# A change to a kernel

A Trainium2 kernel in raw Bass. Each change is traced through the code before it is run; then its result is given, and at the end why.

## The inputs

From the reference program:

~~~python
D_MODEL = 1024
BATCH = 1
SEQ = 256
DEPTH = 2
HEAD_DIM = 64
S5_WIDTH = D_MODEL // 4
S5_GROUP = 16
S5_GROUPS = S5_WIDTH // S5_GROUP
S5_STATE = 64
MOBA_WIDTH = 3 * D_MODEL // 8
MOBA_HEADS = MOBA_WIDTH // HEAD_DIM
GDN_WIDTH = 3 * D_MODEL // 8
GDN_HEADS = GDN_WIDTH // HEAD_DIM
MIX_WIDTH = S5_WIDTH + MOBA_WIDTH + GDN_WIDTH
IN_SIZES = (S5_WIDTH, MOBA_WIDTH, MOBA_WIDTH, MOBA_WIDTH,
            GDN_WIDTH, GDN_WIDTH, GDN_WIDTH, GDN_WIDTH, GDN_HEADS, GDN_HEADS)
IN_COLS = sum(IN_SIZES)
MOBA_BLOCK = 256
MOBA_TOPK = 3
MOBA_QBLOCK = 32
GDN_CHUNK = 64
CONV_WIDTH = 4
D_FF = 7 * D_MODEL // 2
N_EXPERTS = 8
TOP_K = 2
N_DENSE = (DEPTH + 1) // 2
N_MOE = DEPTH // 2
DEEPNORM_ALPHA = (2 * DEPTH) ** 0.25
DEEPNORM_BETA = (8 * DEPTH) ** -0.25
LN_EPS = 1e-5
RMS_EPS = 1e-6
kernel_name = "hymba_s5_moba_gdn_deepnorm_moe"
F32 = jnp.float32
~~~

The reference program's inputs, by name, type and shape:

~~~text
x: float32 [1, 256, 1024]
w_in: float32 [2, 1024, 2956]
w_out: float32 [2, 1024, 1024]
s5_lam_re: float32 [2, 16, 64]
s5_lam_im: float32 [2, 16, 64]
s5_log_dt: float32 [2, 16]
s5_b_re: float32 [2, 16, 64, 16]
s5_b_im: float32 [2, 16, 64, 16]
s5_c_re: float32 [2, 16, 16, 64]
s5_c_im: float32 [2, 16, 16, 64]
s5_d: float32 [2, 16, 16]
s5_glu_w: float32 [2, 256, 256]
s5_glu_b: float32 [2, 256]
gdn_conv_w: float32 [2, 4, 1152]
gdn_a_log: float32 [2, 6]
gdn_dt_bias: float32 [2, 6]
gdn_norm_w: float32 [2, 64]
ln1_g: float32 [2, 1024]
ln1_b: float32 [2, 1024]
ln2_g: float32 [2, 1024]
ln2_b: float32 [2, 1024]
ffn_w_gate: float32 [1, 1024, 3584]
ffn_w_up: float32 [1, 1024, 3584]
ffn_w_down: float32 [1, 3584, 1024]
moe_router: float32 [1, 1024, 8]
moe_w_gate: float32 [1, 8, 1024, 3584]
moe_w_up: float32 [1, 8, 1024, 3584]
moe_w_down: float32 [1, 8, 3584, 1024]
~~~

## The kernel

This version passes the check below. Parts that the changes do not touch are left out, as marked.

~~~python
from contextlib import ExitStack
import numpy as np
import concourse.bass as bass
from concourse import mybir
ALU = mybir.AluOpType
ACT = mybir.ActivationFunctionType
F32 = mybir.dt.float32
F32R = mybir.dt.float32r
I32 = mybir.dt.int32
AX_X = mybir.AxisListType.X
P = 128
D = 1024
T = 256
L = 2
NB = T // P
KT = D // P
S5W, MBW, GDW = 256, 384, 384
HD = 64
NH = 6
CH = 64
NC = T // CH
ST = 8
FF = 3584
FC = FF // 512
NE = 8
ALPHA = float((2 * L) ** 0.25)
SCALE = HD ** -0.5
NEG = -1.0e30
C_U, C_Q, C_K, C_V = 0, 256, 640, 1024
C_G, C_Z = 1408, 2560
IN_COLS = 2956
ZAB = IN_COLS - C_Z
WIN = [(0, 512), (512, 512), (1024, 384), (1408, 512), (1920, 512), (2432, 524)]
SLOT = KT * 524
SLOTS = 4
PIECE = 2048
RAWS, PARTS = 7, 3
SEQ = [(w, 0, p) for w in "GU" for p in range(2)]
# ... lines 39 to 41 left out
AT = {key: r for r, key in enumerate(SEQ)}
NP = len(SEQ)
# ... lines 44 to 46 left out
CO = {n: 128 * i for i, n in enumerate(_names)}
C_REV = 128 * len(_names)
C_EPS6, C_EPS5, C_HPI, C_ONE = C_REV + 8, C_REV + 9, C_REV + 10, C_REV + 11
CW = C_REV + 12
# ... lines 51 to 53 left out
    same = (a // CH) == (b // CH)
    c = np.zeros((P, CW), np.float32)
    def put(name, v):
        c[:, CO[name]:CO[name] + P] = v
# ... lines 58 to 73 left out
PO, PW = {}, 0
# ... lines 75 to 78 left out
A_XT, A_SLOTS = 0, KT * T
A_ZS = A_SLOTS + SLOTS * SLOT
A_ZF = A_ZS + 12544
A_PHASE = A_ZF + 9248
ARENA = A_PHASE + 2 * ST * T
A_RAW = A_SLOTS
A_XS = A_RAW + RAWS * PIECE
A_HI = A_XS + 2 * D * NB
A_LO = A_HI + PARTS * PIECE
A_HT = A_LO + PARTS * PIECE
A_SG = A_HT + 4096
A_H = A_SG + 1024
A_PK = A_H + 1024
assert A_H + 1024 <= A_PHASE
O_BP, O_CP, O_M, O_S = 0, 2304, 4352, 8448
O_PT = 0
O_DT, O_U, O_T, O_A, O_MM, O_LA = 0, 1536, 3072, 4608, 6144, 9216
O_SQ, O_RN, O_TG = 4608, 6144, 7680
O_SIG = 12032
O_QKV, O_Z = 0, 2304
O_UT, O_QKM, O_MV, O_CIN, O_Y, O_GW = 3072, 3584, 5120, 5888, 8224, 8736
O_KV, O_KG, O_KD, O_UP, O_WT, O_VP, O_O, O_ST = 3072, 4608, 5376, 6144, 6912, 7680, 8448, 3072
def build(nc, x_in, w_in, w_out, consts, params, s5_b, glu_w, ln, wg, wu, wd, mg, mu, md, out):
    ctx = ExitStack()
    with ctx:
        def sb(name, cols, dt=F32):
            return ctx.enter_context(nc.sbuf_tensor(name, [P, cols], dt))
        sems = {}
        def sem(name):
            sems[name] = ctx.enter_context(nc.semaphore(name))
            return sems[name]
        arena = sb("arena", ARENA)
        arena_at = nc.sbuf_base - 4 * ARENA
        def parts(name, at, cols):
            return nc.alloc_sbuf_tensor_at(name, [P, cols], F32R, offset=arena_at + 4 * at)
        x = sb("x", NB * D)[:, :].rearrange("p (b d) -> p b d", b=NB)
        xT = arena[:, A_XT:A_XT + KT * T].rearrange("p (k t) -> p k t", k=KT)
        cst = sb("cst", CW)
        par = sb("par", PW)
        score_rows = sb("score_rows", NH * 3 * P)
        lnrow = score_rows[:, 0:2 * D].rearrange("p (g d) -> p g d", g=2)
        phase = arena[:, A_PHASE:A_PHASE + 2 * ST * T]
        s5s = sb("s5s", 24 * L * ST)
        small = sb("small", 256)
        count_i = sb("count_i", 2, I32)
        pos = sb("pos", 2 * 17)[:, :].rearrange("p (b e) -> p b e", b=2)
        comb = sb("comb", 2 * 17)[:, :].rearrange("p (b e) -> p b e", b=2)
        rt = sb("rt", 160)
        ps = ctx.enter_context(nc.psum_tensor("ps", [P, 8, 512], F32))
        def C(name, rows=slice(0, P)):
            return cst[rows, CO[name]:CO[name] + P]
        ident = C("ident")
        def slot(s):
            return arena[:, A_SLOTS + s * SLOT:A_SLOTS + (s + 1) * SLOT]
        def zs(o, n):
            return arena[:, A_ZS + o:A_ZS + o + n]
        def zf(o, n):
            return arena[:, A_ZF + o:A_ZF + o + n]
        cos_t = phase[:, 0:ST * T].rearrange("p (j t) -> p j t", j=ST)
        sin_t = phase[:, ST * T:2 * ST * T].rearrange("p (j t) -> p j t", j=ST)
        b_pad = zs(O_BP, 2048).rearrange("p (j r s) -> p j r s", j=ST, r=2)
        c_pad = zs(O_CP, 2048).rearrange("p (j r f) -> p j r f", j=ST, r=2)
        mt = [zs(O_M + 1024 * i, 1024) for i in range(4)]
        states = [zs(O_S + 2048 * r, 2048).rearrange("p (j t) -> p j t", j=ST) for r in range(2)]
        uT = zf(O_UT, 512).rearrange("p (f t) -> p f t", f=2)
        gw = zf(O_GW, 512).rearrange("p (k n) -> p k n", k=2)
        ys = zf(O_Y, 512).rearrange("p (f t) -> p f t", f=2)
        sig = zs(O_SIG, 512).rearrange("p (f t) -> p f t", f=2)
        qkm = zf(O_QKM, 1536).rearrange("p (t n) -> p t n", t=6)
        mv = zf(O_MV, 768).rearrange("p (b n) -> p b n", b=2)
        sc = score_rows[:, :].rearrange("p (h n) -> p h n", h=NH)
        pT = zs(O_PT, 2304).rearrange("p (h n) -> p h n", h=NH)
        qkv = zf(O_QKV, 2304).rearrange("p (c t) -> p c t", c=9)
        zt = zf(O_Z, 768).rearrange("p (b n) -> p b n", b=2)
        cin = zf(O_CIN, 9 * 259).rearrange("p (c t) -> p c t", c=9)
        sq = zs(O_SQ, 1536).rearrange("p (c t) -> p c t", c=6)
        rn = zs(O_RN, 1536).rearrange("p (c t) -> p c t", c=6)
        def by_pair(o):
            return zs(o, 1536).rearrange("p (i c) -> p i c", i=12)
        tg, dt_, U, Tm, A = by_pair(O_TG), by_pair(O_DT), by_pair(O_U), by_pair(O_T), by_pair(O_A)
        M = [by_pair(O_MM), by_pair(O_MM + 1536)]
        LA = zs(O_LA, 3072).rearrange("p (i w c) -> p i w c", i=12, w=2)
        kv = zf(O_KV, 1536).rearrange("p (w b n) -> p w b n", w=2, b=2)
        kg = zf(O_KG, 768).rearrange("p (b n) -> p b n", b=2)
        kd = zf(O_KD, 768).rearrange("p (b n) -> p b n", b=2)
        up = zf(O_UP, 768).rearrange("p (b n) -> p b n", b=2)
        wT = zf(O_WT, 768).rearrange("p (j t) -> p j t", j=3)
        vp = zf(O_VP, 768).rearrange("p (b n) -> p b n", b=2)
        o = zf(O_O, 768).rearrange("p (b n) -> p b n", b=2)
        S = zf(O_ST, 384).rearrange("p (j e) -> p j e", j=3)
        osq = up
        raw = [arena[:, A_RAW + PIECE * i:A_RAW + PIECE * (i + 1)] for i in range(RAWS)]
        hi = [parts(f"hi{i}", A_HI + PIECE * i, PIECE) for i in range(PARTS)]
        lo = [parts(f"lo{i}", A_LO + PIECE * i, PIECE) for i in range(PARTS)]
        xs = [parts(f"xs{i}", A_XS + NB * D * i, NB * D) for i in range(2)]
        xs_x = [t[:, :].rearrange("p (k t) -> p k t", k=KT) for t in xs]
        hT_d = [[parts(f"hTd{i}{q}", A_HT + 2048 * i + 1024 * q, 1024) for q in range(2)] for i in range(2)]
        hT_e = [[parts(f"hTe{i}{q}", A_HT + 1024 * i + 512 * q, 512) for q in range(2)] for i in range(2)]
        ye = [parts(f"ye{q}", A_HT + 2048 + 1024 * q, 1024) for q in range(2)]
        xg = [parts(f"xg{q}", A_XT + D * q, D) for q in range(2)]
        sg = arena[:, A_SG:A_SG + 1024]
        hh = arena[:, A_H:A_H + 1024]
        pick = parts("pick", A_PK, T)[:, :].rearrange("p (b s) -> p b s", b=2)
        pickT = parts("pickT", A_PK + T, T)
        def sm(a, n):
            return small[:, a:a + n]
        ab = sm(0, 24).rearrange("p (b c) -> p b c", b=2)
        xx, l1, beta, g_i, gsum = sm(24, 12), sm(36, 12), sm(48, 12), sm(60, 12), sm(72, 48)
        eg, ekl, eS, ngc, rsum, rinv = sm(120, 12), sm(132, 12), sm(144, 24), sm(168, 12), sm(180, 12), sm(192, 12)
        nmax, ss = sm(204, 12), sm(216, 12)
        stats, mvar, rstd = sm(228, 12), sm(240, 2), sm(242, 1)
        nA = sm(244, 12)
        std = sb("std", 4)
        ctmp = zs(2048, T)
        gbh = sb("gbh", 4)
        def by_bh(t):
            return t.rearrange("p (r j b) -> p b j r", r=2, j=3)
        slot_loaded = [sem(f"slot_loaded_{s}") for s in range(SLOTS)]
        raw_loaded = [sem(f"raw_loaded_{s}") for s in range(RAWS)]
        hi_ready, lo_ready, piece_used = sem("hi_ready"), sem("lo_ready"), sem("piece_used")
        wo_used = sem("wo_used")
        x_loaded, cst_loaded, par_loaded, b_loaded, glu_loaded, ln_loaded = (
            sem(n) for n in ("x_loaded", "cst_loaded", "par_loaded", "b_loaded", "glu_loaded", "ln_loaded"))
        ident_loaded, tail_loaded = sem("ident_loaded"), sem("tail_loaded")
        x_ready, xt_psum, xt_act, xt_dve = (sem(n) for n in ("x_ready", "xt_psum", "xt_act", "xt_dve"))
        proj_psum, proj_evac = sem("proj_psum"), sem("proj_evac")
        s5_step, s5_reduced, s5_sines = sem("s5_step"), sem("s5_reduced"), sem("s5_sines")
        phase_ready, c_ready = sem("phase_ready"), sem("c_ready")
        s5_params = sem("s5_params")
        bu_psum, bu_used, states_ready = sem("bu_psum"), sem("bu_used"), sem("states_ready")
        y_psum, y_sum, y_gelu, glu_psum, glu_sig = (sem(n) for n in ("y_psum", "y_sum", "y_gelu", "glu_psum",
                                                                      "glu_sig"))
        glu_bias = sem("glu_bias")
        sc_psum, sc_evac, sc_max, sc_exp, sc_norm = (sem(n) for n in ("sc_psum", "sc_evac", "sc_max", "sc_exp",
                                                                       "sc_norm"))
        pt_psum, pt_evac, pv_psum, pv_evac = (sem(n) for n in ("pt_psum", "pt_evac", "pv_psum", "pv_evac"))
        conv_done, silu_done, sq_done = sem("conv_done"), sem("silu_done"), sem("sq_done")
        nrm_psum, nrm_ln, nrm_ready, qk_ready = (sem(n) for n in ("nrm_psum", "nrm_ln", "nrm_ready", "qk_ready"))
        turned_back, turned, conv_v = sem("turned_back"), sem("turned"), sem("conv_v")
        m0_ready = sem("m0_ready")
        gate_in, gate_ln, gate_tanh, g_ready, tg_ready = (sem(n) for n in ("gate_in", "gate_ln", "gate_tanh",
                                                                            "g_ready", "tg_ready"))
        nA_exp = sem("nA_exp")
        gs_psum, gs_evac, gs_dve, gs_exp, kd_ready = (sem(n) for n in ("gs_psum", "gs_evac", "gs_dve", "gs_exp",
# ... lines 223 to 244 left out
        dve_step, act_step, pool_step = sem("dve_step"), sem("act_step"), sem("pool_step")
        def at(i, each, n):
            return n if i is None else i * each + (each + n)
        def blocks_of(i):
            return NB if i is None else 1
        AFTER_H = [AT["G", 1, 0]] + [AT["D", j - 1, 0] for j in range(1, FC)]
        def h_bank(i, j):
            return 6 if i is not None else 4 if j else 0
        class Order:
            def __init__(self, eng, s):
                self.eng, self.s, self.n = eng, s, 0
            def __call__(self, ins):
                ins.then_inc(self.s, 1)
                self.n += 1
            def wait(self):
                if self.n:
                    self.eng.wait_ge(self.s, self.n)
            def then(self, ins):
                self(ins)
                self.wait()
        def in_chunk(l, c):
            c0, n = WIN[c]
            return w_in[l].rearrange("(k p) n -> p k n", p=P)[:, :, c0:c0 + n], KT * n
        def tall(w, j):
            return w.rearrange("(k p) n -> p k n", p=P)[:, 4 * j:4 * (j + 1), :]
        def piece(wg_, wu_, wd_, r):
            w, j, p = SEQ[r]
            if w == "D":
                return wd_.rearrange("(k p) n -> p k n", p=P)[:, 4 * j + 2 * p:4 * j + 2 * p + 2, :]
            return (wg_ if w == "G" else wu_).rearrange("(k p) f -> p k f", p=P)[:, 4 * p:4 * p + 4,
                                                                                 512 * j:512 * (j + 1)]
        def tiles_of(t, r):
            return t[:, 0:PIECE].rearrange("p (k n) -> p k n", k=2 if SEQ[r][0] == "D" else 4)
        def slot_wide(s, n=512):
            return slot(s)[:, 0:KT * n].rearrange("p (k n) -> p k n", k=KT)
        def slot_tall(s):
            return slot(s)[:, 0:4096].rearrange("p (k n) -> p k n", k=4)
# ... lines 282 to 284 left out
            def load_mixer(l):
                for c in range(8):
                    if c >= SLOTS:
                        sp.wait_ge(proj_psum, 13 * l + (2, 4, 6, 8)[c - SLOTS])
                    elif l and c < 3:
                        sp.wait_ge(lo_ready, (NP - 4, NP - 2, NP)[c])
                    elif l:
                        sp.wait_ge(piece_used, AT["U", FC - 1, 1] + 1)
                    dst, src = (slot_wide(c % SLOTS, WIN[c][1]), in_chunk(l, c)[0]) if c < 6 else \
                        (slot_tall(c % SLOTS), tall(w_out[l], c - 6))
                    sp.dma_start(dst, src).then_inc(slot_loaded[c % SLOTS], 16)
            def first_pieces(l, *w):
                for r in range(RAWS):
                    if r < 4:
                        sp.wait_ge(proj_psum, 13 * l + (10, 10, 13, 13)[r])
                    elif r < 6:
                        sp.wait_ge(wo_used, l + 1)
                    else:
                        sp.wait_ge(res_psum, 4 * (l + 1))
                    sp.dma_start(tiles_of(raw[r], r), piece(*w, r)).then_inc(raw_loaded[r], 16)
            def expert_weights(e):
                return [w[0, bass.ds(e, 1)].rearrange("one a b -> (one a) b") for w in (mg, mu, md)]
            def next_piece(i, r, *w):
                if r != RAWS + 1:
                    sp.wait_ge(lo_ready, at(i, NP, r - RAWS + 1 + (r == RAWS)))
                sp.dma_start(tiles_of(raw[r % RAWS], r % NP), piece(*w, r % NP)).then_inc(raw_loaded[r % RAWS], 16)
            def stream(first):
                with sp.Fori(first, first + NE - 1) as i:
                    own, following = expert_weights(i - first), expert_weights(i - (first - 1))
                    for r in range(RAWS, NP + RAWS):
                        next_piece(i, r, *(own if r < NP else following))
                for r in range(RAWS, NP):
                    next_piece(first + NE - 1, r, *expert_weights(NE - 1))
# ... lines 318 to 374 left out
        def turn_forward(eng, step, t):
            tt = eng.tensor_tensor
            cs = cos_t[:, 4 * t:4 * t + 4, :].rearrange("p j t -> p (j t)")
            sn = sin_t[:, 4 * t:4 * t + 4, :].rearrange("p j t -> p (j t)")
            out_s = [states[r][:, 4 * t:4 * t + 4, :].rearrange("p j t -> p (j t)") for r in range(2)]
            step(tt(mt[0], mt[1], cs, ALU.mult))
            step.then(tt(mt[2], mt[3], sn, ALU.mult))
            step.then(tt(out_s[0], mt[0], mt[2], ALU.subtract))
            step(tt(mt[0], mt[3], cs, ALU.mult))
            step.then(tt(mt[2], mt[1], sn, ALU.mult))
            return tt(out_s[1], mt[0], mt[2], ALU.add)
        @block.gpsimd
        def _(pool):
            step = Order(pool, pool_step)
            pool.dma_start(cst[:, C_REV:CW], consts[:, C_REV:CW]).then_inc(tail_loaded, 16)
            pool.dma_start(par[:, :], params).then_inc(par_loaded, 16)
            pool.wait_ge(slot_loaded[0], 16)
            pool.dma_start(cst[:, P:C_REV], consts[:, P:C_REV]).then_inc(cst_loaded, 16)
            pool.dma_start(b_pad, s5_b[0]).then_inc(b_loaded, 16)
            pool.dma_start(gw, glu_w[0]).then_inc(glu_loaded, 16)
            for l in range(L):
                if l:
                    pool.wait_ge(piece_used, NP)
                    pool.dma_start(b_pad, s5_b[1]).then_inc(b_loaded, 16)
                    pool.dma_start(gw, glu_w[1]).then_inc(glu_loaded, 16)
                pool.wait_ge(turned_back, l + 1)
                pool.wait_ge(phase_ready, l + 1)
                turn_forward(pool, step, 0).then_inc(turned, 1)
                cw = par[:, PO["conv"] + 36 * l:PO["conv"] + 36 * (l + 1)].rearrange("p (c w) -> p c w", c=9)
                for c in range(6, 9):
                    pool.wait_ge(proj_evac, 13 * l + 7 + c // 2)
                    for w in range(4):
                        cb = cw[:, c, w:w + 1].to_broadcast([P, T])
# ... lines 408 to 414 left out
                        else:
                            step.then(ins)
                pool.wait_ge(pt_psum, NH * (l + 1))
                pool.dma_start(lnrow, ln[2 * l].partition_broadcast(P)).then_inc(ln_loaded, 16)
                pool.wait_ge(la_ready, 6 * (l + 1))
# ... lines 420 to 442 left out
        def _(act):
            af = nc.scalar.activation
            step = Order(act, act_step)
            def high_part(i, r):
                act.wait_ge(raw_loaded[r % RAWS], at(i, 16 * NP // RAWS, 16 * (r // RAWS + 1)))
                if i is not None or r >= PARTS:
                    act.wait_ge(piece_used, at(i, NP, r - PARTS + 1))
                af(hi[r % PARTS][:, :], raw[r % RAWS], ACT.Copy).then_inc(hi_ready, 1)
            def gathered(i):
                act.wait_ge(xg_psum, at(i, 2, 1))
                if i is None:
                    act.wait_ge(lg_psum, 1)
                else:
                    act.wait_ge(piece_used, at(i, NP, AT["U", FC - 1, 1] + 1))
                af(xg[0][:, :], ps[:, 2:4, :].rearrange("p a n -> p (a n)"), ACT.Copy).then_inc(xg_hi, 1)
            def channel_mixer(i, more):
                nb = blocks_of(i)
                hT = hT_d if i is None else hT_e
                for r in range(NP):
                    w, j, p = SEQ[r]
                    if r == NP - 1 and i is not None:
                        for c in range(2):
                            if c == 0:
                                act.wait_ge(down_part, i + 4)
                            else:
                                act.wait_ge(piece_used, at(i, NP, NP))
                            af(ye[0][:, 512 * c:512 * (c + 1)], ps[:, c, :], ACT.Copy).then_inc(ye_hi, 1)
                    if r + PARTS < NP:
                        high_part(i, r + PARTS)
# ... lines 472 to 479 left out
                    if r in AFTER_H:
                        j = AFTER_H.index(r)
                        act.wait_ge(ht_psum, at(i, FC, j + 1))
                        src = ps[:, h_bank(i, j):h_bank(i, j) + nb, :].rearrange("p a n -> p (a n)")
                        af(hT[j % 2][0][:, :], src, ACT.Copy).then_inc(ht_hi, 1)
                    if i is not None and r == AT["G", 1, 1]:
                        act.wait_ge(pickt_psum, i + 1)
                        af(pickT[:, :], ps[:, 7, 0:T], ACT.Copy).then_inc(pickt_evac, 1)
                    if i is not None and r == AT["U", FC - 1, 1]:
                        gathered(i)
            for l in range(L):
                n_x = 2 * l
                for q in range(2):
                    act.wait_ge(xt_psum, 4 * n_x + q + 1)
                    af(xT[:, 2 * q:2 * q + 2, :], ps[:, q, :], ACT.Copy).then_inc(xt_act, 1)
                if l == 0:
                    act.wait_ge(par_loaded, 16)
                    af(s5s[:, 0:16], par[:, PO["ldt"]:PO["ldt"] + 16], ACT.Exp).then_inc(s5_step, 1)
                    af(nA, par[:, PO["alog"]:PO["alog"] + 12], ACT.Exp).then_inc(nA_exp, 1)
                    act.wait_ge(tail_loaded, 16)
                    act.wait_ge(s5_reduced, 1)
                    af(s5s[:, 32:48], s5s[:, 64:80], ACT.Sin).then_inc(s5_sines, 1)
                    af(s5s[:, 48:64], s5s[:, 80:96], ACT.Sin, bias=cst[:, C_HPI:C_HPI + 1], scale=-1.0)\
                        .then_inc(s5_sines, 1)
                def evac(n, *pairs):
                    act.wait_ge(proj_psum, 13 * l + n + 1)
                    for k, (dst, src) in enumerate(pairs):
                        ins = af(dst, src, ACT.Copy)
                        if k == len(pairs) - 1:
                            ins.then_inc(proj_evac, 1)
                        else:
                            step(ins)
                if l:
                    act.wait_ge(x_ready, 4)
                evac(0, (uT, ps[:, 4, :]))
                evac(1, (qkm[:, 0:2, :], ps[:, 5, :]))
                evac(2, (qkm[:, 2:4, :], ps[:, 2, :]))
                evac(3, (qkm[:, 4:6, :], ps[:, 3, :]))
                evac(4, (mv[:, 0, :], ps[:, 4, 0:384]))
                evac(5, (mv[:, 1, :], ps[:, 5, 0:384]))
                evac(6, (cin[:, 0:2, 3:259], ps[:, 6, :].rearrange("p (a t) -> p a t", a=2)))
                evac(7, (cin[:, 2:4, 3:259], ps[:, 7, :].rearrange("p (a t) -> p a t", a=2)))
                act.wait_ge(sc_max, l + 1)
                for h in range(NH):
                    for b, (c0, n) in enumerate(((0, P), (P, T))):
                        af(sc[:, h, c0:c0 + n], sc[:, h, c0:c0 + n], ACT.Exp, bias=nmax[:, 6 * b + h:6 * b + h + 1],
                           accum_out=rsum[:, 6 * b + h:6 * b + h + 1]).then_inc(sc_exp, 1)
                evac(8, (cin[:, 4:6, 3:259], ps[:, 0, :].rearrange("p (a t) -> p a t", a=2)))
                evac(9, (cin[:, 6:8, 3:259], ps[:, 1, :].rearrange("p (a t) -> p a t", a=2)))
                evac(10, (cin[:, 8, 3:259], ps[:, 4, 0:T]))
                for b, bank in ((0, 5), (1, 2)):
                    act.wait_ge(proj_psum, 13 * l + 12 + b)
                    step(af(ab[:, b, :], ps[:, bank, 384:396], ACT.Copy))
                    af(zt[:, b, :], ps[:, bank, 0:384], ACT.Silu).then_inc(proj_evac, 1)
                for c in range(3):
                    if c == 2:
                        act.wait_ge(silu_done, 3 * l + 2)
                        act.wait_ge(states_ready, l + 1)
                        af(sq, qkv[:, 0:6, :], ACT.Square).then_inc(sq_done, 1)
                    act.wait_ge(conv_done, 2 * l + c + 1) if c < 2 else act.wait_ge(conv_v, l + 1)
                    af(qkv[:, 3 * c:3 * c + 3, :], qkv[:, 3 * c:3 * c + 3, :], ACT.Silu).then_inc(silu_done, 1)
                act.wait_ge(gate_in, l + 1)
                af(l1, l1, ACT.Exp, scale=-1.0).then_inc(gate_ln, 1)
                act.wait_ge(gate_ln, 2 * l + 1)
                af(l1, l1, ACT.Ln, bias=cst[:, C_ONE:C_ONE + 1]).then_inc(gate_ln, 1)
                act.wait_ge(y_sum, l + 1)
                af(ys, ys, ACT.Gelu_apprx_tanh).then_inc(y_gelu, 1)
                act.wait_ge(proj_evac, 13 * (l + 1))
                af(by_bh(beta), ab[:, :, 6:12].rearrange("p b (j r) -> p b j r", j=3), ACT.Tanh, scale=0.5)\
                    .then_inc(gate_tanh, 1)
                act.wait_ge(glu_psum, l + 1)
                act.wait_ge(glu_bias, 1)
                for f in range(2):
                    af(sig[:, f, :], ps[:, 6, f * T:(f + 1) * T], ACT.Tanh, bias=gbh[:, 2 * l + f:2 * l + f + 1],
                       scale=0.5).then_inc(glu_sig, 1)
                for h in range(NH):
                    act.wait_ge(pt_psum, NH * l + h + 1)
                    af(pT[:, h, :], ps[:, (7, 0)[h % 2], 0:384], ACT.Copy).then_inc(pt_evac, 1)
                act.wait_ge(gs_psum, l + 1)
                af(gsum, ps[:, 5, 0:48], ACT.Copy).then_inc(gs_evac, 1)
                act.wait_ge(gs_evac, l + 1)
                af(eg, gsum[:, 0:12], ACT.Exp).then_inc(gs_exp, 1)
                af(eS, gsum[:, 24:48], ACT.Exp).then_inc(gs_exp, 1)
                act.wait_ge(gs_dve, l + 1)
                af(ekl, ekl, ACT.Exp).then_inc(gs_exp, 1)
                for q, bank in enumerate((2, 3, 6)):
                    act.wait_ge(nrm_psum, 3 * l + q + 1)
                    af(rn[:, 2 * q:2 * q + 2, :], ps[:, bank, :], ACT.Ln, bias=cst[:, C_EPS6:C_EPS6 + 1])\
                        .then_inc(nrm_ln, 1)
                act.wait_ge(nrm_ln, 3 * (l + 1))
                af(rn, rn, ACT.Exp, scale=-0.5).then_inc(nrm_ready, 1)
                act.wait_ge(gb_evac, 3 * (l + 1))
                for i in range(12):
                    af(dt_[:, i, :], dt_[:, i, :], ACT.Exp, bias=ngc[:, i:i + 1]).then_inc(dt_exp, 1)
                for q, bank in enumerate((4, 5, 2)):
                    act.wait_ge(kv_psum, 3 * l + q + 1)
                    dst = zf(O_KV + 512 * q, 512)
                    af(dst, ps[:, bank, :], ACT.Copy).then_inc(kv_evac, 1)
                for n in range(15):
                    act.wait_ge(a_psum, 15 * l + n + 1)
                    g = n % 3
                    if n >= 3:
                        act.wait_ge(xy_psum, 15 * l + n - 2)
                    af(A[:, 4 * g:4 * g + 4, :], ps[:, (2, 5)[n % 2], :], ACT.Copy).then_inc(a_evac, 1)
                for q in range(2):
                    act.wait_ge(w_psum, 2 * l + q + 1)
                    af(wT[:, 2 * q:2 * q + 2 - q, :], ps[:, q, 0:512 - 256 * q], ACT.Copy).then_inc(w_evac, 1)
                for b in range(NB):
                    act.wait_ge(o_ready, NB * l + b + 1)
                    af(osq[:, b, :], o[:, b, :], ACT.Square).then_inc(o_sq, 1)
                    act.wait_ge(o_ss, NB * l + b + 1)
                    af(ss[:, 6 * b:6 * b + 6], ss[:, 6 * b:6 * b + 6], ACT.Sqrt, bias=cst[:, C_EPS6:C_EPS6 + 1],
                       scale=1.0 / HD).then_inc(o_std, 1)
                def norm(n):
                    for b in range(NB):
                        act.wait_ge(ln_var, NB * n + b + 1)
                        af(std[:, b:b + 1], mvar[:, 1:2], ACT.Sqrt, bias=cst[:, C_EPS5:C_EPS5 + 1])\
                            .then_inc(ln_std, 1)
                act.wait_ge(up_psum_, NB * (l + 1))
                for r in range(PARTS):
                    high_part(None if l == 0 else 0, r)
                norm(2 * l)
                if l == 0:
                    for q in range(4):
                        act.wait_ge(xt_psum, 4 * (n_x + 1) + q + 1)
                        af(xs_x[0][:, 2 * q:2 * q + 2, :], ps[:, (4, 3, 6, 7)[q], :], ACT.Copy).then_inc(xs_hi, 1)
                    channel_mixer(None, False)
                    norm(1)
            for b in range(NB):
                act.wait_ge(x_ready, 2 * NB + b + 1)
                af(xs[0][:, b * D:(b + 1) * D], x[:, b, :], ACT.Copy).then_inc(xs_hi, 1)
                for q in range(4 - 2 * b):
                    act.wait_ge(xt_psum, 12 + 4 * b + q + 1)
                    af(xT[:, 2 * q:2 * q + 2, b * P:(b + 1) * P],
                       ps[:, (4, 3, 6, 7)[q], :].rearrange("p (k t) -> p k t", k=2)[:, :, b * P:(b + 1) * P],
                       ACT.Copy).then_inc(xt_act, 1)
            act.wait_ge(gate_exp_in, 1)
            af(rt[:, 100:102], rt[:, 98:100], ACT.Exp).then_inc(gate_exp, 1)
            gathered(None)
            with act.Fori(0, NE - 1) as i:
                channel_mixer(i, True)
            channel_mixer(NE - 1, False)
            act.wait_ge(route_ready, 1)
            most = act.value_load(count_i[0:1, 0:1], min_val=0, max_val=T)
            with act.If(most > P):
                for r in range(PARTS):
                    high_part(NE, r)
                with act.Fori(NE, 2 * NE - 1) as i:
                    channel_mixer(i, True)
                channel_mixer(2 * NE - 1, False)
            for b in range(NB):
                act.wait_ge(ln_var, NB * 3 + b + 1)
                af(std[:, b:b + 1], mvar[:, 1:2], ACT.Sqrt, bias=cst[:, C_EPS5:C_EPS5 + 1]).then_inc(ln_std, 1)
        @block.vector
        def _(dve):
# ... lines 635 to 637 left out
            def pc(name, l, n):
                return par[:, PO[name] + l * n:PO[name] + (l + 1) * n]
            def s5_parameters():
                N = L * ST
# ... lines 642 to 689 left out
                dve.wait_ge(s5_params, 1)
                ts(gbh[:, :], par[:, PO["gb"]:PO["gb"] + 4], 0.5, None, ALU.mult).then_inc(glu_bias, 1)
                dve.wait_ge(nA_exp, 1)
                step.then(ts(nA, nA, -1.0, None, ALU.mult))
# ... lines 694 to 765 left out
            def x_transposed(n, banks):
                for q in range(2, 4):
                    dve.wait_ge(xt_psum, 4 * n + q + 1)
                    v_.tensor_copy(xT[:, 2 * q:2 * q + 2, :], ps[:, banks[q], :]).then_inc(xt_dve, 1)
            def low_part(i, r):
                if i is None and r == PARTS:
                    dve.wait_ge(lo_ready, PARTS)
                dve.wait_ge(hi_ready, at(i, NP, r + 1))
                tt(lo[r % PARTS][:, :], raw[r % RAWS], hi[r % PARTS][:, :].bitcast(F32), ALU.subtract)\
                    .then_inc(lo_ready, 1)
            def pick_tokens(i):
                for b in range(NB):
                    where = pos[:, b, i:i + 1] if isinstance(i, int) else pos[:, b, bass.ds(i, 1)]
                    ts(pick[:, b, :], C("iota"), where, None, ALU.is_equal).then_inc(pick_ready, 1)
            def gathered(i):
                dve.wait_ge(xg_psum, at(i, 2, 2))
                bank = 6 if i is None else 2
                v_.tensor_copy(xg[1][:, :], ps[:, bank:bank + 2, :].rearrange("p a n -> p (a n)")).then_inc(xg_lo, 1)
# ... lines 784 to 786 left out
                def low_ahead(r):
                    if r + PARTS < NP:
                        low_part(i, r + PARTS)
                    elif more:
                        low_part(i + 1, r + PARTS - NP)
# ... lines 792 to 828 left out
            for l in range(L):
# ... lines 830 to 841 left out
                for h in range(NH):
                    bank = (2, 3, 0, 1, 4, 5)[h]
                    dve.wait_ge(sc_psum, NH * l + h + 1)
                    step(stt(sc[:, h, 0:P], ps[:, bank, 0:P], SCALE, C("causal"), ALU.mult, ALU.add))
                    step(ts(sc[:, h, P:2 * P], ps[:, bank, P:2 * P], SCALE, None, ALU.mult))
                    stt(sc[:, h, 2 * P:3 * P], ps[:, bank, 2 * P:3 * P], SCALE, C("causal"), ALU.mult, ALU.add)\
                        .then_inc(sc_evac, 1)
                dve.wait_ge(sc_evac, NH * (l + 1))
                step.wait()
                step(v_.tensor_reduce(nmax[:, 0:6], sc[:, :, 0:P], AX_X, ALU.max))
                step.then(v_.tensor_reduce(nmax[:, 6:12], sc[:, :, P:3 * P], AX_X, ALU.max))
                ts(nmax, nmax, -1.0, None, ALU.mult).then_inc(sc_max, 1)
                s5_scan(l, 1)
                dve.wait_ge(sc_exp, 2 * NH * (l + 1))
                step.then(v_.reciprocal(rinv, rsum))
                for b, (c0, n) in enumerate(((0, P), (P, T))):
# ... lines 858 to 861 left out
                for c in range(6):
                    if c % 2 == 0:
                        dve.wait_ge(proj_evac, 13 * l + 7 + c // 2)
                    step.then(ts(qkv[:, c, :], cin[:, c, 0:T], cw[:, c, 0:1], None, ALU.mult))
                    for w in range(1, 4):
# ... lines 867 to 870 left out
                        else:
                            step.then(ins)
                dve.wait_ge(proj_evac, 13 * (l + 1))
                x3 = xx.rearrange("p (b h) -> p b h", b=2)
                step.then(tt(x3, ab[:, :, 0:6], pc("dtb", l, NH).unsqueeze(1).to_broadcast([P, 2, NH]), ALU.add))
                stt(l1, xx, -1.0, xx, ALU.mult, ALU.max).then_inc(gate_in, 1)
                dve.wait_ge(y_psum, l + 1)
                for f in range(2):
                    stt_out = stt(ys[:, f, :], uT[:, f, :], par[:, PO["d"] + 2 * l + f:PO["d"] + 2 * l + f + 1],
                                  ps[:, 3, f * T:(f + 1) * T], ALU.mult, ALU.add)
                    if f:
                        stt_out.then_inc(y_sum, 1)
                    else:
                        step.then(stt_out)
# ... lines 885 to 892 left out
                tt(tg, C("cum").unsqueeze(1).to_broadcast([P, 12, P]), g_i.unsqueeze(2).to_broadcast([P, 12, P]),
                   ALU.mult).then_inc(tg_ready, 1)
                dve.wait_ge(glu_sig, 2 * (l + 1))
                step.then(stt(sig, sig, 1.0, ys, ALU.add, ALU.mult))
                ts(xT[:, 0:2, :], sig, 0.5, None, ALU.mult).then_inc(mix_ready, 1)
                dve.wait_ge(pv_psum, l + 1)
                step(v_.tensor_copy(xT[:, 2:4, :], ps[:, 1, :]))
# ... lines 900 to 902 left out
                tt(ekl, gsum[:, 12:24], gsum[:, 0:12], ALU.subtract).then_inc(gs_dve, 1)
                dve.wait_ge(nrm_ready, l + 1)
                step(stt(qkv[:, 0:3, :], qkv[:, 0:3, :], SCALE, rn[:, 0:3, :], ALU.mult, ALU.mult))
                tt(qkv[:, 3:6, :], qkv[:, 3:6, :], rn[:, 3:6, :], ALU.mult).then_inc(qk_ready, 1)
                for q, bank in enumerate((7, 0, 1)):
                    dve.wait_ge(gb_psum, 3 * l + q + 1)
# ... lines 909 to 955 left out
                def mixed(b):
                    dve.wait_ge(ot_psum, NB * l + b + 1)
                    v_.tensor_copy(xT[:, 5:8, b * P:(b + 1) * P],
                                   ps[:, 3 + b, 0:384].rearrange("p (j t) -> p j t", j=3)).then_inc(mix_ready, 1)
# ... lines 960 to 1019 left out
            def r8(a, n=16):
                return rt[:, a:a + n].rearrange("p (b e) -> p b e", b=2)
# ... lines 1022 to 1025 left out
            def b8(a):
                return a.unsqueeze(2).to_broadcast([P, 2, NE])
            dve.wait_ge(lg_psum, 1)
            step.then(v_.tensor_copy(lg, ps[:, 0, 0:16].rearrange("p (b e) -> p b e", b=2)))
            def first_max(src, m, one_hot):
                step.then(v_.tensor_reduce(m, src, AX_X, ALU.max))
                step.then(tt(t8, src, b8(m), ALU.is_equal))
                step.then(tt(t8, t8, rev, ALU.mult))
                step.then(v_.tensor_reduce(g1, t8, AX_X, ALU.max))
                step.then(tt(one_hot, rev, b8(g1), ALU.is_equal))
# ... lines 1036 to 1074 left out
        def _(pe):
            mm, tr = nc.tensor.matmul, nc.tensor.transpose
            def chunk(l, c):
                pe.wait_ge(slot_loaded[c % SLOTS], 16 * (2 * l + c // SLOTS + 1))
            def transpose_x(n, banks, blocks=range(NB)):
                for b in blocks:
                    if n:
                        pe.wait_ge(x_ready, NB * (n - 1) + b + 1)
                    for k in range(KT):
                        c0 = (k % 2) * T + b * P
                        ins = tr(ps[:, banks[k // 2], c0:c0 + P], x[:, b, k * P:(k + 1) * P], ident)
                        if (b or n == 3) and k % 2:
                            ins.then_inc(xt_psum, 1)
                if n in (0, 2):
                    pe.wait_ge(xt_act, n + 2)
                    pe.wait_ge(xt_dve, n + 2)
            def features(bank, col, w, c0, last=None):
                for k in range(KT):
                    ins = mm(ps[:, bank, col:col + T], w[:, k, c0:c0 + P], xT[:, k, :], start=(k == 0),
                             stop=(k == KT - 1))
                return ins
            def tokens(bank, n, w, c0, b):
                for k in range(KT):
                    ins = mm(ps[:, bank, 0:n], xT[:, k, b * P:(b + 1) * P], w[:, k, c0:c0 + n], start=(k == 0),
                             stop=(k == KT - 1))
                return ins
            PRODUCTS = ((0, hi), (1, hi), (0, lo))
# ... lines 1102 to 1115 left out
            def channel_mixer(i):
# ... lines 1117 to 1187 left out
                pe.wait_ge(ht_lo, at(i, FC, FC))
                for k, bank in enumerate((2, 3, 7, 6)):
                    c, b = divmod(k, 2)
                    pe.wait_ge(ye_lo, i * 2 + (c + 1))
# ... lines 1192 to 1197 left out
            for l in range(L):
# ... lines 1199 to 1210 left out
                def s5_in(t):
                    re, im = ((6, 0), (6, 2))[t]
                    for r, bank in ((0, re), (1, im)):
                        for jj in range(4):
                            ins = mm(ps[:, bank + jj // 2, (jj % 2) * T:(jj % 2 + 1) * T], b_pad[:, 4 * t + jj, r, :],
                                     uT[:, t, :], start=True, stop=True)
                    ins.then_inc(bu_psum, 1)
                pe.wait_ge(b_loaded, 16 * (l + 1))
                pe.wait_ge(proj_evac, 13 * l + 1)
                s5_in(0)
                chunk(l, 2)
                pe.wait_ge(proj_evac, 13 * l + 2)
                tokens(4, 384, w[2], 0, 0).then_inc(proj_psum, 1)
                tokens(5, 384, w[2], 0, 1).then_inc(proj_psum, 1)
# ... lines 1225 to 1229 left out
                features(7, T, w[3], 3 * P).then_inc(proj_psum, 1)
                pe.wait_ge(proj_evac, 13 * l + 6)
                for h in range(NH):
                    bank = (2, 3, 0, 1, 4, 5)[h]
                    j, rows = h // 2, slice(64 * (h % 2), 64 * (h % 2) + 64)
                    mm(ps[:, bank, 0:P], qkm[rows, j, 0:P], qkm[rows, 3 + j, 0:P], start=True, stop=True)
                    mm(ps[:, bank, P:3 * P], qkm[rows, j, P:T], qkm[rows, 3 + j, :], start=True, stop=True)\
                        .then_inc(sc_psum, 1)
                pe.wait_ge(proj_evac, 13 * l + 8)
                pe.wait_ge(sc_evac, NH * l + 2)
                s5_in(1)
                chunk(l, 4)
                pe.wait_ge(sc_evac, NH * l + 4)
                features(0, 0, w[4], 0)
                features(0, T, w[4], P).then_inc(proj_psum, 1)
                features(1, 0, w[4], 2 * P)
                features(1, T, w[4], 3 * P).then_inc(proj_psum, 1)
                chunk(l, 5)
                pe.wait_ge(sc_evac, NH * (l + 1))
                pe.wait_ge(bu_used, 2 * l + 2)
                features(4, 0, w[5], 0).then_inc(proj_psum, 1)
                tokens(5, ZAB, w[5], P, 0).then_inc(proj_psum, 1)
                tokens(2, ZAB, w[5], P, 1).then_inc(proj_psum, 1)
                pe.wait_ge(c_ready, l + 1)
                pe.wait_ge(turned, l + 1)
                pe.wait_ge(states_ready, l + 1)
                for f in range(2):
                    for k in range(8):
                        j, r = 4 * f + k // 2, k % 2
                        ins = mm(ps[:, 3, f * T:(f + 1) * T], c_pad[:, j, r, :], states[r][:, j, :],
                                 start=(k == 0), stop=(k == 7))
                ins.then_inc(y_psum, 1)
                pe.wait_ge(glu_loaded, 16 * (l + 1))
                pe.wait_ge(y_gelu, l + 1)
                for f in range(2):
                    for k in range(2):
                        ins = mm(ps[:, 6, f * T:(f + 1) * T], gw[:, k, f * P:(f + 1) * P], ys[:, k, :],
                                 start=(k == 0), stop=(k == 1))
                ins.then_inc(glu_psum, 1)
                pe.wait_ge(sc_norm, 2 * (l + 1))
                pe.wait_ge(proj_evac, 13 * l + 9)
                for h in range(NH):
                    if h >= 2:
                        pe.wait_ge(pt_evac, NH * l + h - 1)
                    for q in range(3):
                        ins = tr(ps[:, (7, 0)[h % 2], q * P:(q + 1) * P], sc[:, h, q * P:(q + 1) * P], ident)
                    ins.then_inc(pt_psum, 1)
                pe.wait_ge(pt_evac, NH * (l + 1))
                pe.wait_ge(proj_evac, 13 * l + 11)
                for h in range(NH):
                    j, rows = h // 2, slice(64 * (h % 2), 64 * (h % 2) + 64)
                    bank, c0 = ((1, 0), (1, T), (4, 0))[j]
                    vc = slice(h * HD, (h + 1) * HD)
                    mm(ps[rows, bank, c0:c0 + P], mv[:, 0, vc], pT[:, h, 0:P], start=True, stop=True)
                    mm(ps[rows, bank, c0 + P:c0 + T], mv[:, 0, vc], pT[:, h, P:2 * P], start=True, stop=False)
                    ins = mm(ps[rows, bank, c0 + P:c0 + T], mv[:, 1, vc], pT[:, h, 2 * P:3 * P], start=False,
                             stop=True)
                ins.then_inc(pv_psum, 1)
                pe.wait_ge(g_ready, l + 1)
                pe.wait_ge(proj_evac, 13 * (l + 1))
                for q, name in enumerate(("cum", "same", "ch0", "ch1")):
                    ins = mm(ps[:, 5, 12 * q:12 * q + 12], C(name), g_i, start=True, stop=True)
                ins.then_inc(gs_psum, 1)
                pe.wait_ge(sq_done, l + 1)
                pe.wait_ge(glu_sig, 2 * (l + 1))
                for q, bank in enumerate((2, 3, 6)):
                    mm(ps[:, bank, :], C("same"), sq[:, 2 * q:2 * q + 2, :], start=True, stop=True)\
                        .then_inc(nrm_psum, 1)
                pe.wait_ge(tg_ready, l + 1)
                pe.wait_ge(pv_evac, l + 1)
                for q, bank in enumerate((7, 0, 1)):
                    mm(ps[:, bank, :], C("ones"), tg[:, 4 * q:4 * q + 4, :], start=True, stop=True)\
                        .then_inc(gb_psum, 1)
                pe.wait_ge(qk_ready, l + 1)
                pe.wait_ge(silu_done, 3 * (l + 1))
                pe.wait_ge(gs_evac, l + 1)
                pe.wait_ge(nrm_ln, 3 * (l + 1))
                for n in range(12):
                    wh, b, j = n // 6, (n // 3) % 2, n % 3
                    ins = tr(ps[:, (4, 5, 2)[n // 4], (n % 4) * P:(n % 4 + 1) * P],
                             qkv[:, 3 + 3 * wh + j, b * P:(b + 1) * P], ident)
                    if n % 4 == 3:
                        ins.then_inc(kv_psum, 1)
                pe.wait_ge(gb_evac, 3 * (l + 1))
                pe.wait_ge(kv_evac, 3 * l + 1)
                for i in range(12):
                    r, j, b = i // 6, i % 6 // 2, i % 2
                    rows = slice(64 * r, 64 * r + 64)
                    ins = mm(ps[:, (3, 6, 7, 0, 1, 4)[i // 2], b * T:(b + 1) * T].rearrange("p (w c) -> p w c", w=2),
                             qkv[rows, 3 + j, b * P:(b + 1) * P], qkv[rows, j:j + 4:3, b * P:(b + 1) * P],
                             start=True, stop=True)
                    if b:
                        ins.then_inc(kk_psum, 1)
                for g in range(3):
                    pe.wait_ge(m0_ready, 6 * l + 2 * g + 2)
                    pe.wait_ge(la_ready, 6 * l + (4, 5, 6)[g])
                    for i in range(4):
                        ins = tr(ps[:, (0, 1, 3)[g], i * P:(i + 1) * P], M[0][:, 4 * g + i, :], ident)
                    ins.then_inc(t_psum, 1)
                pe.wait_ge(u_ready, 6 * (l + 1))
                pe.wait_ge(kv_evac, 3 * (l + 1))
                for v in range(5):
                    pe.wait_ge(m_ready, 5 * l + v + 1)
                    for g in range(3):
# ... lines 1334 to 1340 left out
                        for i in range(4 * g, 4 * g + 4):
                            ins = mm(ps[:, (2, 5)[n % 2], (i % 4) * P:(i % 4 + 1) * P], M[(v + 1) % 2][:, i, :],
                                     Tm[:, i, :], start=True, stop=True)
                        ins.then_inc(a_psum, 1)
                    for g in range(3):
                        n = 3 * v + g
                        pe.wait_ge(a_evac, 15 * l + n + 1)
                        for i in range(4 * g, 4 * g + 4):
                            c0 = (i % 4) * P
                            if v < 4:
                                mm(ps[:, (0, 1, 3)[g], c0:c0 + P], U[:, i, :], A[:, i, :], start=True, stop=True)
                            ins = mm(ps[:, (4, 6, 7)[g], c0:c0 + P], A[:, i, :], U[:, i, :], start=True, stop=True)
                        ins.then_inc(xy_psum, 1)
                pe.wait_ge(xy_used, 15 * (l + 1))
                pe.wait_ge(a_evac, 15 * (l + 1))
                pe.wait_ge(s_zero, l + 1)
                for j in range(3):
                    for b in range(NB):
                        for r in range(2):
                            i = 6 * r + 2 * j + b
                            ins = mm(ps[64 * r:64 * r + 64, j // 2, (j % 2) * T + b * P:(j % 2) * T + (b + 1) * P],
                                     kg[:, b, (2 * j + r) * HD:(2 * j + r + 1) * HD], U[:, i, :],
                                     start=True, stop=True)
                ins.then_inc(w_psum, 2)
                for b in range(NB):
                    for h in range(NH):
                        i = 6 * (h % 2) + 2 * (h // 2) + b
                        ins = mm(ps[:, (2, 5)[b], h * HD:(h + 1) * HD], U[:, i, :],
                                 kv[:, 1, b, h * HD:(h + 1) * HD], start=True, stop=True)
                    ins.then_inc(up_psum_, 1)
                pe.wait_ge(w_evac, 2 * (l + 1))
                wo = [slot_tall((6 + c) % SLOTS) for c in range(2)]
                def project(k, bank_at, first, final):
                    b, c = divmod(bank_at, 2)
                    return mm(ps[:, (0, 1, 2, 5)[bank_at], :], xT[:, k, b * P:(b + 1) * P],
                              wo[k // 4][:, k % 4, 512 * c:512 * (c + 1)], start=first, stop=final)
                for n in range(NC):
# ... lines 1378 to 1382 left out
                    for j in range(3):
                        ins = mm(ps[rows, 3, j * P:(j + 1) * P], wT[:, j, toks], S[:, j, :], start=True, stop=True)
                    ins.then_inc(ws_psum, 1)
                    if n:
                        pe.wait_ge(qs_used, NC * l + n)
                    for j in range(3):
                        ins = mm(ps[rows, 4, j * P:(j + 1) * P], qkv[:, j, toks], S[:, j, :], start=True, stop=True)
                    ins.then_inc(qs_psum, 1)
                    pe.wait_ge(vp_ready, NC * l + n + 1)
# ... lines 1392 to 1442 left out
            mm(ps[:, 1, 16:24], C("ones"), sel_[:, 0:8], start=True, stop=False)
            mm(ps[:, 1, 16:24], C("ones"), sel_[:, 8:16], start=False, stop=True).then_inc(pos_psum, 1)
            pe.wait_ge(xs_lo, 4 + NB)
            gather(None, 0)
# ... lines 1447 to 1454 left out
def tiles(a):
    return np.moveaxis(a.reshape(*a.shape[:-1], a.shape[-1] // P, P), -1, 0)
def kernel(x, w_in, w_out, s5_lam_re, s5_lam_im, s5_log_dt, s5_b_re, s5_b_im, s5_c_re, s5_c_im, s5_d, s5_glu_w,
# ... lines 1458 to 1465 left out
    G, N, Q = 16, 64, 16
# ... lines 1467 to 1495 left out
    for name in order:
        a = np.ascontiguousarray(arr[name])
        sent[f"in_{name}"] = a
        args.append(nc.dram_tensor(f"in_{name}", a.shape, mybir.dt.from_np(a.dtype), kind="ExternalInput").ap())
    out = nc.dram_tensor("out_0", (1, T, D), F32, kind="ExternalOutput").ap()
# ... lines 1501 to 1504 left out
~~~

## The check

Each version is built for the chip and then run in the instruction-level simulator with its race detector on. The run must end, and the outputs must be finite and agree with the reference within bounds. A version can fail by a data race, a semaphore race, a deadlock, NaN or inf, wrong values, a read of memory that it has not written, or a refusal by the build. The simulator fills memory that was never written with NaN and refuses most reads of bytes that still belong to an earlier tile.

## Change 1, to the kernel above

~~~diff
--- before.py
+++ after.py
@@ -536,6 +536,9 @@
                         act.wait_ge(silu_done, 3 * l + 2)
                         act.wait_ge(states_ready, l + 1)
                         af(sq, qkv[:, 0:6, :], ACT.Square).then_inc(sq_done, 1)
+                        for h in range(NH):
+                            act.wait_ge(pt_psum, NH * l + h + 1)
+                            af(pT[:, h, :], ps[:, (7, 0)[h % 2], 0:384], ACT.Copy).then_inc(pt_evac, 1)
                     act.wait_ge(conv_done, 2 * l + c + 1) if c < 2 else act.wait_ge(conv_v, l + 1)
                     af(qkv[:, 3 * c:3 * c + 3, :], qkv[:, 3 * c:3 * c + 3, :], ACT.Silu).then_inc(silu_done, 1)
                 act.wait_ge(gate_in, l + 1)
@@ -547,14 +550,17 @@
                 act.wait_ge(proj_evac, 13 * (l + 1))
                 af(by_bh(beta), ab[:, :, 6:12].rearrange("p b (j r) -> p b j r", j=3), ACT.Tanh, scale=0.5)\
                     .then_inc(gate_tanh, 1)
+                for q, bank in enumerate((2, 3, 6)):
+                    act.wait_ge(nrm_psum, 3 * l + q + 1)
+                    af(rn[:, 2 * q:2 * q + 2, :], ps[:, bank, :], ACT.Ln, bias=cst[:, C_EPS6:C_EPS6 + 1])\
+                        .then_inc(nrm_ln, 1)
+                act.wait_ge(nrm_ln, 3 * (l + 1))
+                af(rn, rn, ACT.Exp, scale=-0.5).then_inc(nrm_ready, 1)
                 act.wait_ge(glu_psum, l + 1)
                 act.wait_ge(glu_bias, 1)
                 for f in range(2):
-                    af(sig[:, f, :], ps[:, 6, f * T:(f + 1) * T], ACT.Tanh, bias=gbh[:, 2 * l + f:2 * l + f + 1],
+                    af(sig[:, f, :], ps[:, 7, f * T:(f + 1) * T], ACT.Tanh, bias=gbh[:, 2 * l + f:2 * l + f + 1],
                        scale=0.5).then_inc(glu_sig, 1)
-                for h in range(NH):
-                    act.wait_ge(pt_psum, NH * l + h + 1)
-                    af(pT[:, h, :], ps[:, (7, 0)[h % 2], 0:384], ACT.Copy).then_inc(pt_evac, 1)
                 act.wait_ge(gs_psum, l + 1)
                 af(gsum, ps[:, 5, 0:48], ACT.Copy).then_inc(gs_evac, 1)
                 act.wait_ge(gs_evac, l + 1)
@@ -562,12 +568,6 @@
                 af(eS, gsum[:, 24:48], ACT.Exp).then_inc(gs_exp, 1)
                 act.wait_ge(gs_dve, l + 1)
                 af(ekl, ekl, ACT.Exp).then_inc(gs_exp, 1)
-                for q, bank in enumerate((2, 3, 6)):
-                    act.wait_ge(nrm_psum, 3 * l + q + 1)
-                    af(rn[:, 2 * q:2 * q + 2, :], ps[:, bank, :], ACT.Ln, bias=cst[:, C_EPS6:C_EPS6 + 1])\
-                        .then_inc(nrm_ln, 1)
-                act.wait_ge(nrm_ln, 3 * (l + 1))
-                af(rn, rn, ACT.Exp, scale=-0.5).then_inc(nrm_ready, 1)
                 act.wait_ge(gb_evac, 3 * (l + 1))
                 for i in range(12):
                     af(dt_[:, i, :], dt_[:, i, :], ACT.Exp, bias=ngc[:, i:i + 1]).then_inc(dt_exp, 1)
@@ -1259,13 +1259,6 @@
                         ins = mm(ps[:, 3, f * T:(f + 1) * T], c_pad[:, j, r, :], states[r][:, j, :],
                                  start=(k == 0), stop=(k == 7))
                 ins.then_inc(y_psum, 1)
-                pe.wait_ge(glu_loaded, 16 * (l + 1))
-                pe.wait_ge(y_gelu, l + 1)
-                for f in range(2):
-                    for k in range(2):
-                        ins = mm(ps[:, 6, f * T:(f + 1) * T], gw[:, k, f * P:(f + 1) * P], ys[:, k, :],
-                                 start=(k == 0), stop=(k == 1))
-                ins.then_inc(glu_psum, 1)
                 pe.wait_ge(sc_norm, 2 * (l + 1))
                 pe.wait_ge(proj_evac, 13 * l + 9)
                 for h in range(NH):
@@ -1274,7 +1267,20 @@
                     for q in range(3):
                         ins = tr(ps[:, (7, 0)[h % 2], q * P:(q + 1) * P], sc[:, h, q * P:(q + 1) * P], ident)
                     ins.then_inc(pt_psum, 1)
+                pe.wait_ge(sq_done, l + 1)
+                pe.wait_ge(proj_evac, 13 * (l + 1))
+                pe.wait_ge(y_sum, l + 1)
+                for q, bank in enumerate((2, 3, 6)):
+                    mm(ps[:, bank, :], C("same"), sq[:, 2 * q:2 * q + 2, :], start=True, stop=True)\
+                        .then_inc(nrm_psum, 1)
                 pe.wait_ge(pt_evac, NH * (l + 1))
+                pe.wait_ge(glu_loaded, 16 * (l + 1))
+                pe.wait_ge(y_gelu, l + 1)
+                for f in range(2):
+                    for k in range(2):
+                        ins = mm(ps[:, 7, f * T:(f + 1) * T], gw[:, k, f * P:(f + 1) * P], ys[:, k, :],
+                                 start=(k == 0), stop=(k == 1))
+                ins.then_inc(glu_psum, 1)
                 pe.wait_ge(proj_evac, 13 * l + 11)
                 for h in range(NH):
                     j, rows = h // 2, slice(64 * (h % 2), 64 * (h % 2) + 64)
@@ -1290,12 +1296,8 @@
                 for q, name in enumerate(("cum", "same", "ch0", "ch1")):
                     ins = mm(ps[:, 5, 12 * q:12 * q + 12], C(name), g_i, start=True, stop=True)
                 ins.then_inc(gs_psum, 1)
-                pe.wait_ge(sq_done, l + 1)
+                pe.wait_ge(tg_ready, l + 1)
                 pe.wait_ge(glu_sig, 2 * (l + 1))
-                for q, bank in enumerate((2, 3, 6)):
-                    mm(ps[:, bank, :], C("same"), sq[:, 2 * q:2 * q + 2, :], start=True, stop=True)\
-                        .then_inc(nrm_psum, 1)
-                pe.wait_ge(tg_ready, l + 1)
                 pe.wait_ge(pv_evac, l + 1)
                 for q, bank in enumerate((7, 0, 1)):
                     mm(ps[:, bank, :], C("ones"), tg[:, 4 * q:4 * q + 4, :], start=True, stop=True)\
~~~

### Trace

1. Hunks in order.
 - ACT, c == 2 branch: adds the six pT copies (reads banks 7/0, writes `zs(O_PT, 2304)`, `pt_psum`/`pt_evac`) after the Square and before the `conv_v` wait.
 - ACT after `gate_tanh`: adds the rn Ln/Exp (banks 2, 3, 6). The sig Tanh reads bank 7 instead of 6. The old pT copies go.
 - ACT: the old rn block goes, with its `nrm_psum` and `nrm_ln` waits.
 - PE: the glu matmuls leave their place before the score transposes.
 - PE: after the transposes, the nrm matmuls (with `sq_done`, `proj_evac`, `y_sum`), then `pt_evac`, then glu into bank 7.
 - PE: the old nrm block goes; `tg_ready` and `glu_sig` stand before gb.

2. Can ACT and PE deadlock? In layer 0 PE issues y and waits `sc_norm` 2 and `proj_evac` 9. For h = 0, 1 it transposes at once; h = 2 needs `pt_evac` 1 and h = 5 needs 4. ACT copies h = 0 at `pt_psum` 1, h = 2 at 3, h = 5 at 6. PE's next wait, `sq_done` 1, comes from the Square ahead of those copies. `y_sum` needs `y_psum`, already issued, and `proj_evac` 13, incremented before the c loop. No cycle there.

3. Does the later part block? PE issues nrm with no need of gelu. ACT then passes silu, the gate functions, gelu and Tanh, and reaches Ln with `nrm_psum` 1, 2, 3 available. Glu needs `pt_evac` 6 and `y_gelu` 1, both earlier on ACT. Layer 1 shifts the counts alike: `pt_evac` 12, `nrm_psum` 4 to 6. This closes.

4. Are banks 2, 3 and 6 free for the early nrm? Bank 3 held y, read by DVE: `pe.wait_ge(y_sum, l + 1)`. Bank 2 held projection 12: `proj_evac` 13(l+1). Bank 6 held s5_in(1): `pe.wait_ge(bu_used, 2 * l + 2)` stands earlier on PE. Kv's reuse of bank 2 still waits `nrm_ln` 3(l+1). Free.

5. Is bank 7 free for glu? Its transposes for h = 0, 2, 4 are copied before `pe.wait_ge(pt_evac, NH * (l + 1))`. Gb writes bank 7 after `pe.wait_ge(glu_sig, 2 * (l + 1))`, so both Tanh reads are complete. Free.

6. Does early rn hit live SBUF? rn is zs 6144..7680, inside mt (4352..8448). Pool's use of mt ends at `turned`, which PE waits before y. The DVE scan's internals are left out, but PE also waits `states_ready`, and nrm follows both. No printed conflict.

7. Does early pT hit live SBUF? pT is zs 0..2304, 384 columns a head: h = 0 is 0..384, h = 3 is 1152..1536, h = 5 is 1920..2304. b_pad is 0..2048; its readers, s5_in, precede the transposes on PE, and the Trainium skill states that TensorE matmuls start and complete in program order. But `ctmp = zs(2048, T)` is 2048..2304, inside head 5's slice.

8. Who uses ctmp? Pool's convolution over c = 6, 7, 8 builds `cb = ... .to_broadcast([P, T])` and ends in either an increment or `step.then(ins)`; its middle lines are left out. A tap product formed from a broadcast needs somewhere to stand before being added, and ctmp, a [P, T] block, fits that use. The exact line is unseen.

9. What ordered pT after Pool before? The old copies came after all three silu steps, the last of which waits `act.wait_ge(conv_v, l + 1)`, Pool's completion. Now all six copies precede it. Remaining waits on the path to h = 5 in the c loop: `conv_done` 2l+1 and 2l+2 (DVE's convolution), `silu_done` 3l+2 (ACT's own), `states_ready`, `pt_psum` up to 6. Behind `pt_psum` PE holds `turned` (Pool, before its convolution), `sc_norm` and `proj_evac`. None covers Pool's taps. Pool starts c = 8 only at `proj_evac` 11 and each channel runs several serialized instructions. The engines run independently unless a semaphore joins them, as the Trainium skill's architecture page says, so ACT's write of 2048..2304 and Pool's accesses there are unordered.

10. Could Pool's later `pt_psum` wait help? It holds only the lnrow load, after the convolution, and orders the opposite direction. The gap stays open.

11. Banks, counts and waits elsewhere close. The pT copy of head 5 against ctmp is the one fault, present regardless of which side arrives first; the race detector should report it before any wrong value in the v convolution is compared. The reservation is that ctmp's user lines are unseen. Forecast: a data race.

Verdict before the run: it fails with a data race (chance of passing: 8 in 100).

### Result

The version failed with a data race.

~~~text
RaceCondition: Single-core race (core 0)
WRITE(arena) without proper synchronization with prior op READ(arena) which is Pool instruction #37, but this WRITE is only synchronized with Pool instructions through #16.
Prior Instruction I-1021 :  PL TensorTensor wait:S[pool_step]>=25 out=[dt.float32@arena_set+33408:[[44704, 128], [1, 256]]] in=[dt.float32@arena_set+33408:[[44704, 128], [1, 256]], dt.float32@arena_set+20864:[[44704, 128], [1, 256]]] op=AluOpType.add  update:S[conv_v]++1
Current Instruction I-1325 : ACT Activation wait:S[pt_psum]>=6 out=[dt.float32@arena_set+20736:[[44704, 128], [1, 384]]] in=[dt.float32@ps_set:[[4096, 128], [1, 384]], 0, 1, 0] func=ActivationFunctionType.Copy  update:S[pt_evac]++1
~~~

## Trying a fix

Step 9 found it: I-1325 writes head 5 at arena 20736..21120, and Pool's add #37, which increments `conv_v`, reads `ctmp` at 20864..21120. Heads 0 to 4 end at 20736. Only the last copy needs `conv_v` first, so the other five stay early.

~~~diff
--- before.py
+++ after.py
@@ -538,4 +538,6 @@
                         af(sq, qkv[:, 0:6, :], ACT.Square).then_inc(sq_done, 1)
                         for h in range(NH):
+                            if h == NH - 1:
+                                act.wait_ge(conv_v, l + 1)
                             act.wait_ge(pt_psum, NH * l + h + 1)
                             af(pT[:, h, :], ps[:, (7, 0)[h % 2], 0:384], ACT.Copy).then_inc(pt_evac, 1)
~~~

The wait puts head 5's copy after Pool's last tap, the reader named in the message. Pool's convolution needs `proj_evac` up to 11, which ACT has given, and its `pt_psum` wait comes after `conv_v`, so the printed waits close no cycle. No count changes. Heads 0 to 4 stay outside `ctmp`. The risk left is a second fault, such as early `rn` or the moved bank use against left-out lines; the printed guards cover these. Chance of passing: 88 in 100.

The patched version passed the check.

The run confirms that one wait clears the reported pair and that no second fault shows in the simulator; the patched version was not run on a chip. The patch cures the fault and keeps the change. It gives up only head 5's copy running beside Pool's convolution, as the third silu waits for `conv_v` anyway. The same wait on PE before head 5's transposes is another place, not run.

## Why change 1 failed

The rule is this: where one engine writes bytes that another engine reads or writes, a semaphore, or a chain of them, must order the two uses. In the passing kernel the copies followed the third silu, whose `act.wait_ge(conv_v, l + 1)` stood after Pool's last tap.

A chip is exposed too: the Trainium skill says engines run independently and unsynchronized access to the same memory is a real hazard. An early copy could spoil a tap product, or a late product spoil head 5's probabilities (not run).

The trace in hindsight. The forecast of a data race was right, and steps 7 to 9 decided it. Step 10's "It holds only the lnrow load" is false: the `la_ready` wait and Pool's later instructions stand behind it as well; nothing rested on that. Step 8 guessed at left-out lines that Pool's taps use `ctmp`; the message settles it. Step 6's doubt over the scan's left-out lines on `mt` is met by the patched version keeping the early rn, in the simulator only.

To carry over. When a write to a shared arena moves ahead of a semaphore wait, list each scratch view overlapping its whole range, last loop trip included, and check that another wait still orders its users on every engine.
